# A change to a kernel

A Trainium2 kernel in Tile. Each change is traced through the code before it is run; then its result is given, and at the end why.

## The inputs

From the reference program:

~~~python
D_MODEL = 1024
BATCH = 1
SEQ = 512
DEPTH = 2
EXPAND = 2
D_INNER = EXPAND * D_MODEL
CHUNK = 128
NORM_EPS = 1e-6
S5_WIDTH = D_INNER // 2
S5_GROUP = 16
S5_GROUPS = S5_WIDTH // S5_GROUP
S5_STATE = 64
SSD_WIDTH = D_INNER - S5_WIDTH
SSD_HEAD_DIM = 64
SSD_HEADS = SSD_WIDTH // SSD_HEAD_DIM
SSD_GROUPS = 2
SSD_REP = SSD_HEADS // SSD_GROUPS
SSD_STATE = 128
SSD_CONV = 4
SSD_CONV_DIM = SSD_WIDTH + 2 * SSD_GROUPS * SSD_STATE
AB_PROJ = D_INNER + S5_WIDTH + SSD_CONV_DIM + SSD_HEADS
RET_HEADS = 4
RET_QK_DIM = D_MODEL // RET_HEADS
RET_V_DIM = D_INNER // RET_HEADS
RET_PROJ = 2 * RET_HEADS * RET_QK_DIM + 2 * D_INNER
ROPE_BASE = 10000.0
N_EVEN = (DEPTH + 1) // 2
N_ODD = DEPTH // 2
kernel_name = 's5_ssd_retention_hybrid'
F32 = jnp.float32
_first_inputs = setup_inputs
_narrow_inputs = setup_inputs
~~~

The reference program's inputs, by name, type and shape:

~~~text
x: float32 [1, 512, 1024]
layer_norm_w: float32 [2, 1024]
ab_w_in: float32 [1, 1024, 4624]
s5_lam_re: float32 [1, 64, 64]
s5_lam_im: float32 [1, 64, 64]
s5_log_dt: float32 [1, 64]
s5_b_re: float32 [1, 64, 64, 16]
s5_b_im: float32 [1, 64, 64, 16]
s5_c_re: float32 [1, 64, 16, 64]
s5_c_im: float32 [1, 64, 16, 64]
s5_d: float32 [1, 1024]
s5_glu_w: float32 [1, 1024, 1024]
s5_glu_b: float32 [1, 1024]
ssd_conv_w: float32 [1, 4, 1536]
ssd_conv_b: float32 [1, 1536]
ssd_dt_bias: float32 [1, 16]
ssd_a_log: float32 [1, 16]
ssd_d: float32 [1, 16]
ssd_norm_w: float32 [1, 1024]
ab_w_out: float32 [1, 2048, 1024]
ret_w_in: float32 [1, 1024, 6144]
ret_gn_w: float32 [1, 2048]
ret_gn_b: float32 [1, 2048]
ret_w_out: float32 [1, 2048, 1024]
final_norm_w: float32 [1024]
~~~

## The kernel

This version passes the check below. Parts that the changes do not touch are left out, as marked.

~~~python
# ... lines 1 to 5 stand in the diff
from concourse import mybir
from concourse.masks import make_identity
from concourse._compat import with_exitstack
F32 = mybir.dt.float32
F32R = mybir.dt.float32r
I32 = mybir.dt.int32
AF = mybir.ActivationFunctionType
ALU = mybir.AluOpType
P = 128
SEQ = 512
D = 1024
KD = D // P
EPS = 1e-6
# ... lines 19 to 24 stand in the diff
LN2_LO = -2.12194440e-4
TWO_PI_1 = 6.28125
TWO_PI_2 = 0.0019350051879882812
TWO_PI_3 = 2.0 * math.pi - 6.28125 - 0.0019350051879882812
@with_exitstack
def trunk_kernel(ctx: ExitStack, tc: tile.TileContext, a: dict, out: bass.AP, dbg=None):
    nc = tc.nc
# ... lines 32 to 38 stand in the diff
    def acc(name):
        return pp.tile([P, 512], F32, name=name, tag="acc", bufs=4)
    def aux(name):
        return pp.tile([P, 512], F32, name=name, tag="aux", bufs=4)
    def dump(key, ap):
        if dbg is not None and key in dbg:
            sp.dma_start(dbg[key], ap)
    def const(name, shape, src=None):
        t = cp.tile(shape, F32, name=name)
# ... lines 48 to 60 stand in the diff
        ks = list(ks)
        for i, k in enumerate(ks):
            pe.matmul(ps, wh[:, k, :], xh[k], start=start and i == 0, stop=False)
            pe.matmul(ps, wh[:, k, :], xl[k], start=False, stop=False)
            pe.matmul(ps, wl[:, k, :], xh[k], start=False, stop=stop and i == len(ks) - 1)
# ... lines 66 to 72 stand in the diff
    vec.memset(ones, 1.0)
    def rsqrt_small(y, ss, n, name):
        ms = sm.tile([P, 4], F32, name=name + "ms", tag="rs_ms", bufs=2)
        vec.tensor_scalar(ms, ss, 1.0 / n, EPS, op0=ALU.mult, op1=ALU.add)
        yi = sm.tile([P, 4], I32, name=name + "yi", tag="rs_yi", bufs=2)
        vec.tensor_scalar(yi, ms.bitcast(I32), 1, None, op0=ALU.logical_shift_right)
        vec.tensor_scalar(yi, yi, -1.0, 1597463007.0, op0=ALU.mult, op1=ALU.add)
        cur = yi.bitcast(F32)
        for it in range(3):
            t = sm.tile([P, 4], F32, name=f"{name}t{it}", tag="rs_t", bufs=2)
# ... lines 83 to 86 left out
    def rstd(sqs, n, name, tmp, bc):
        ps = aux(name + "ps")
        for c in range(NC4):
            for i, s in enumerate(sqs):
                pe.matmul(ps[:, c:c + 1], s[:, c * P:(c + 1) * P], ones[:, 0:1],
                          start=i == 0, stop=i == len(sqs) - 1)
        y = sm.tile([P, 4], F32, name=name + "y", tag="rs_y", bufs=4)
        rsqrt_small(y, ps[:, 0:4], n, name)
        if bc is None:
            return y
        vec.tensor_tensor(tmp.rearrange("p (c l) -> p c l", c=NC4),
                          ident.unsqueeze(1).broadcast_to([P, NC4, P]),
                          y.unsqueeze(2).broadcast_to([P, NC4, P]), op=ALU.mult)
        pb = aux(name + "pb")
        pe.matmul(pb, ones, tmp, start=True, stop=True)
        act.activation(bc, pb, AF.Copy)
        return y
    def t(name, dt=F32):
# ... lines 105 to 143 stand in the diff
        v = sv.tile(sA, F32, name="dt_v")
        vec.tensor_tensor(v, ps_v[:, 0:64].rearrange("p (c h) -> p c h", c=NC4),
                          hpar[:, 0, :].unsqueeze(1).broadcast_to(sA), op=ALU.add)
        e = sv.tile(sA, F32, name="dt_e")
        vec.scalar_tensor_tensor(e, v, -1.0, v, op0=ALU.mult, op1=ALU.max)
        act.activation(e, e, AF.Exp, scale=-1.0)
        ea = sv.tile([P, 16], F32, name="ea")
        act.activation(ea, hpar[:, 1, :], AF.Exp)
        s_ = sv.tile(sA, F32, name="dt_s")
        vec.tensor_scalar(s_, e, 2.0, None, op0=ALU.add)
        vec.reciprocal(s_, s_)
        vec.tensor_tensor(s_, s_, e, op=ALU.mult)
        z = sv.tile(sA, F32, name="dt_z")
        vec.tensor_tensor(z, s_, s_, op=ALU.mult)
        q = sv.tile(sA, F32, name="dt_q")
        vec.tensor_scalar(q, z, 1.0 / 15, None, op0=ALU.mult)
        for n in (13, 11, 9, 7, 5, 3):
            vec.scalar_tensor_tensor(q, q, 1.0 / n, z, op0=ALU.add, op1=ALU.mult)
        vec.scalar_tensor_tensor(q, q, 1.0, s_, op0=ALU.add, op1=ALU.mult)
        vec.tensor_scalar(v, v, 0.0, None, op0=ALU.max)
        dtn = sv.tile(sA, F32, name="dtn")
        vec.scalar_tensor_tensor(dtn, q, 2.0, v, op0=ALU.mult, op1=ALU.add)
        da = sv.tile(sA, F32, name="da")
# ... lines 167 to 174 stand in the diff
        aT = t("aT")[0:16].rearrange("p (c l) -> p c l", c=NC4)
# ... lines 176 to 201 stand in the diff
            cs = slice(c * P, (c + 1) * P)
            ps_cb = aux(f"cb{c}")
            for gr in range(2):
                pe.matmul(ps_cb[:, gr * P:(gr + 1) * P], bT[gr][:, cs], cT[gr][:, cs], start=True, stop=True)
# ... lines 206 to 218 stand in the diff
                    pe.transpose(ps_b[:, gr * P:(gr + 1) * P], bT[gr][:, cs], ident)
                bn = sv.tile([P, 2, P], F32, name=f"bn{c}", tag="bn", bufs=2)
# ... lines 221 to 244 stand in the diff
                    nprev = t(f"prev{c}{gr}")
                    if c == 0:
                        act.activation(nprev, ps_s, AF.Copy)
                    else:
                        vec.tensor_tensor(nprev.rearrange("p (h d) -> p h d", d=64),
                                          prev[gr].rearrange("p (h d) -> p h d", d=64),
                                          cd.unsqueeze(2).broadcast_to([P, 8, 64]), op=ALU.mult)
                        vec.tensor_tensor(nprev, nprev, ps_s, op=ALU.add)
                if c > 0:
                    act.activation(abc, abc, AF.Exp)
                    pool.tensor_tensor(abc, abc, cT[gr][:, cs].unsqueeze(1).broadcast_to([P, 8, P]), op=ALU.mult)
                ps_y = aux(f"y{c}{gr}")
                for pr in range(4):
# ... lines 258 to 264 stand in the diff
                    m = 4 * gr + pr
                    vec.scalar_tensor_tensor(yb[m][:, cs], xbc[m][:, cs], chp[:, 0, m:m + 1],
# ... lines 267 to 299 stand in the diff
                m = 4 * gr + i
                vec.scalar_tensor_tensor(yb[m], yb[m], chp[:, 1, m:m + 1], rg, op0=ALU.mult, op1=ALU.mult)
                h, lo = t(f"ybh{m}", F32R), t(f"ybl{m}", F32R)
# ... lines 303 to 344 stand in the diff
        t1, t2 = conj_tmp
        eng.tensor_tensor(t1, xr, yr, op=ALU.mult)
        eng.tensor_tensor(t2, xi, yi, op=ALU.mult)
        eng.tensor_tensor(orr, t1, t2, op=ALU.subtract)
        eng.tensor_tensor(t1, xr, yi, op=ALU.mult)
        eng.tensor_tensor(t2, xi, yr, op=ALU.mult)
        eng.tensor_tensor(oi, t1, t2, op=ALU.add)
    def s5_params(lctx, sv, cp, fp):
        W = 64
        cnt = [0]
        def s(name=None, w=W):
            cnt[0] += 1
            return sv.tile([P, w], F32, name=f"s5s{cnt[0]}", tag="s5s", bufs=14)
        pr = sv.tile([P, 3, W], F32, name="s5p")
        sp.dma_start(pr, a["s5p"])
        def exp_parts(x):
# ... lines 361 to 364 left out
            vec.tensor_scalar(n, n, MAGIC, None, op0=ALU.subtract)
# ... lines 366 to 379 left out
        vec.tensor_tensor(dt, em, sf, op=ALU.add)
# ... lines 381 to 384 left out
        vec.tensor_tensor(xa, lr, dt, op=ALU.mult)
        sf, em = exp_parts(xa)
        mag = s()
        vec.tensor_tensor(mag, em, sf, op=ALU.add)
        em1 = s()
        vec.scalar_tensor_tensor(em1, sf, -1.0, em, op0=ALU.add, op1=ALU.add)
        th = s()
        vec.tensor_tensor(th, li, dt, op=ALU.mult)
        n = s()
        vec.tensor_scalar(n, th, 0.5 / math.pi, MAGIC, op0=ALU.mult, op1=ALU.add)
        vec.tensor_scalar(n, n, MAGIC, None, op0=ALU.subtract)
# ... lines 396 to 402 left out
        vec.tensor_tensor(zz, hh, hh, op=ALU.mult)
        qq = sv.tile([P, 2 * W], F32, name="s5qq")
        vec.tensor_scalar(qq, zz, 1.0 / math.factorial(13), None, op0=ALU.mult)
        for k in (11, 9, 7, 5, 3):
            sg = 1.0 if (k // 2) % 2 == 0 else -1.0
            vec.scalar_tensor_tensor(qq, qq, sg / math.factorial(k), zz, op0=ALU.add, op1=ALU.mult)
        vec.scalar_tensor_tensor(qq, qq, 1.0, hh, op0=ALU.add, op1=ALU.mult)
        sh, ch = qq[:, 0:W], qq[:, W:]
# ... lines 411 to 414 left out
        vec.scalar_tensor_tensor(st, sh, 2.0, ch, op0=ALU.mult, op1=ALU.mult)
        vec.tensor_tensor(pw[:, 1, 1, :], st, mag, op=ALU.mult)
        vec.scalar_tensor_tensor(nr, sh, -2.0, sh, op0=ALU.mult, op1=ALU.mult)
        vec.tensor_tensor(nr, nr, mag, op=ALU.mult)
        vec.tensor_tensor(nr, nr, em1, op=ALU.add)
        vec.tensor_scalar(pw[:, 1, 0, :], nr, 1.0, None, op0=ALU.add)
        den, t1, t2 = s(), s(), s()
        vec.tensor_tensor(den, lr, lr, op=ALU.mult)
        vec.tensor_tensor(t1, li, li, op=ALU.mult)
        vec.tensor_tensor(den, den, t1, op=ALU.add)
        vec.reciprocal(den, den)
        cf = sv.tile([P, 2, W], F32, name="s5cf")
        ai = pw[:, 1, 1, :]
        vec.tensor_tensor(t1, nr, lr, op=ALU.mult)
        vec.tensor_tensor(t2, ai, li, op=ALU.mult)
        vec.tensor_tensor(t1, t1, t2, op=ALU.add)
        vec.tensor_tensor(cf[:, 0, :], t1, den, op=ALU.mult)
        vec.tensor_tensor(t1, ai, lr, op=ALU.mult)
        vec.tensor_tensor(t2, nr, li, op=ALU.mult)
        vec.tensor_tensor(t1, t1, t2, op=ALU.subtract)
# ... lines 435 to 437 left out
        for lo_, n_ in ((1, 1), (2, 2), (4, 4)):
            base = pw[:, lo_, :, :]
            sh_ = [P, n_, W]
            cmul(vec, (pw[:, lo_ + 1:lo_ + 1 + n_, 0, :], pw[:, lo_ + 1:lo_ + 1 + n_, 1, :]),
                 (pw[:, 1:1 + n_, 0, :], pw[:, 1:1 + n_, 1, :]),
                 (base[:, 0, :].unsqueeze(1).broadcast_to(sh_), base[:, 1, :].unsqueeze(1).broadcast_to(sh_)),
                 sh_, "pw", (cm1[:, 0:n_, :], cm2[:, 0:n_, :]))
        al = f0(fp, "s5al", [P, 8, 2, 32])
        sb = [P, 8, 32]
        cmul(vec, (al[:, :, 0, :], al[:, :, 1, :]),
             (pw[:, 1:9, 0, 32:64], pw[:, 1:9, 1, 32:64]),
             (cf[:, 0, 32:64].unsqueeze(1).broadcast_to(sb), cf[:, 1, 32:64].unsqueeze(1).broadcast_to(sb)),
             sb, "al", (cm1[:, :, 0:32], cm2[:, :, 0:32]))
        al_d = dp.tile([8, 2, P, 32], F32, name="al_d")
        sp.dma_start(al_d.rearrange("k c q f -> q (k c) f"), al.rearrange("p k c f -> p (k c) f"))
        a8 = sv.tile([P, 2, 2, 32], F32, name="s5a8")
# ... lines 454 to 457 left out
        dump("pw", pw), dump("cf", cf)
        return dict(pw=pw, al_d=al_d, cf=cf, a8=a8)
    def f0(fp, name, shape):
        return fp.tile(shape, F32, name=name, tag="f")
    def s5_early(s5, f):
        kd = dp.tile([4, P, 2, 256], F32, name="kd")
        zt = f("s5z", [P, 2, P])
        pool.memset(zt, 0.0)
# ... lines 466 to 472 stand in the diff
        for j in range(4):
            U = f(f"U{j}", [P, 16, NK])
            for tt in range(T5):
                sp.dma_start(U[16 * tt:16 * tt + 16],
                             u_d[tt, 256 * j:256 * j + 256, :].rearrange("(g c) k -> c g k", c=16))
            Us.append(U)
            alt, bt = [], []
            for c in range(2):
                al = f(f"al{j}{c}", [P, 2, 16, 32])
                for tt in range(T5):
                    src = s5["al_d"][T5 - 1 - tt, c, :, :].rearrange("(h g) f -> h g f", h=2)[:, 16 * j:16 * j + 16, :]
                    sp.dma_start(al[16 * tt:16 * tt + 16].rearrange("p h g f -> p h (g f)"),
                                 src.rearrange("h g f -> h (g f)").partition_broadcast(16))
                b = f(f"b{j}{c}", [P, 2, 16, 32])
                sp.dma_start(b, a["s5bP"][j, c])
                alt.append(al), bt.append(b)
            pss = [aux(f"S{j}{c}") for c in range(2)]
            for par in range(2):
                gs = slice(8 * par, 8 * par + 8)
                Pt = f(f"P{j}{par}", [P, 8, 2, 2, 32])
                for c, (i0, i1, op) in enumerate((((0, 0), (1, 1), ALU.subtract), ((0, 1), (1, 0), ALU.add))):
                    tm = f(f"tm{j}{par}{c}", [P, 2, 2, 8, 32])
                    eng = pool if c else vec
                    eng.tensor_tensor(tm[:, 0], alt[i0[0]][:, :, gs, :], bt[i0[1]][:, :, gs, :], op=ALU.mult)
                    eng.tensor_tensor(tm[:, 1], alt[i1[0]][:, :, gs, :], bt[i1[1]][:, :, gs, :], op=ALU.mult)
                    eng.tensor_tensor(Pt[:, :, c, :, :].rearrange("p g h f -> p h g f"), tm[:, 0], tm[:, 1], op=op)
                for i in range(8):
                    for c in range(2):
                        pe.matmul(pss[c][64 * par:64 * par + 64, i * NK:(i + 1) * NK],
                                  Pt[:, i, c].rearrange("p h f -> p (h f)"), U[:, 8 * par + i, :],
                                  start=True, stop=True)
# ... lines 504 to 509 stand in the diff
            m2 = sv.tile([P, 2, 32], F32, name=f"sn{k}", tag="sm2", bufs=2)
            vec.tensor_tensor(m2[:, 0], a8[:, 1, 0], X[:, 1, :, k], op=ALU.mult)
            vec.tensor_tensor(m2[:, 1], a8[:, 1, 1], X[:, 0, :, k], op=ALU.mult)
# ... lines 513 to 588 stand in the diff
                sp.dma_start(u.rearrange("p (t k) -> p t k", t=T5),
                             u_d[:, (2 * j + par) * P:(2 * j + par + 1) * P, :].rearrange("t c k -> c t k"))
                uj.append(u.rearrange("p (t k) -> p t k", t=T5))
            yp = [t(f"yp{j}{par}") for par in range(2)]
# ... lines 593 to 599 stand in the diff
                        uj[par][:, 4 * th:4 * th + 4, :], chp[:, 2, 2 * j + par:2 * j + par + 1],
                        ps_t.rearrange("p (t r k) -> p t r k", t=4, r=2)[:, :, par, :], op0=ALU.mult, op1=ALU.add)
            for par in range(2):
                y = t(f"y5{j}{par}")
                act.activation(y.rearrange("p (k t) -> p t k", t=T5),
                               yp[par].rearrange("p (t k) -> p t k", t=T5), AF.Gelu_apprx_tanh)
# ... lines 606 to 616 stand in the diff
        dect = []
        for h in range(4):
            d = tt_(f"dect{h}")
            sp.dma_start(d, a["dect"][h])
            dect.append(d)
        hh, hl, sq = [], [], []
# ... lines 623 to 635 stand in the diff
        vec.tensor_copy(rnat, y_)
        vec.tensor_tensor(cosT, cosT, rbc, op=ALU.mult)
        vec.tensor_tensor(sinT, sinT, rbc, op=ALU.mult)
        def proj(src, name):
            ps = acc(name)
            mm3(ps, ld_w(src, name), hh, hl)
            return ps
        def rot(h, which):
            pe_, po_ = (proj(a["w_qk"][h, which, i], f"qk{h}{which}{i}") for i in range(2))
            r = []
            for i, (x0, x1, op) in enumerate(((pe_, po_, ALU.subtract), (po_, pe_, ALU.add))):
                t1, t2 = tt_(f"rt{h}{which}{i}"), tt_(f"ru{h}{which}{i}")
                vec.tensor_tensor(t1, x0, cosT, op=ALU.mult)
                vec.tensor_tensor(t2, x1, sinT, op=ALU.mult)
                pool.tensor_tensor(t1, t1, t2, op=op)
                r.append(t1)
            return r
        def qkv(h):
            q = rot(h, 0)
# ... lines 655 to 666 stand in the diff
                        kk = 2 * qd + i
                        pe.matmul(ps[c], hh[kk][:, cs], wh[:, i, :], start=kk == 0, stop=False)
                        pe.matmul(ps[c], hh[kk][:, cs], wl[:, i, :], start=False, stop=False)
                        pe.matmul(ps[c], hl[kk][:, cs], wh[:, i, :], start=False, stop=kk == KD - 1)
            v = []
            for c in range(NC4):
                x = tt_(f"v{h}{c}s")
                mu = sm.tile([P, 1], F32, name=f"mu{h}{c}", tag="mu", bufs=4)
                act.activation(x, ps[c], AF.Identity, scale=rnat[:, c:c + 1], accum_out=mu)
                vec.tensor_scalar(mu, mu, -1.0 / 512, None, op0=ALU.mult)
                vec.tensor_scalar(x, x, mu, None, op0=ALU.add)
                v.append(x)
            sc = []
            for s in range(NC4):
                n = SEQ - s * P
                x = tt_(f"sc{h}{s}")
                pss = aux(f"sc{h}{s}p")
# ... lines 684 to 686 left out
                sc.append(x)
            o, sqs = [], []
            for vt in range(4):
                pso = aux(f"o{h}{vt}p")
# ... lines 691 to 696 left out
                act.activation(sx, x, AF.Square)
                if vt:
                    pool.tensor_tensor(sqs[0], sqs[0], sx, op=ALU.add)
                o.append(x), sqs.append(sx)
            ro, dgo = tt_(f"ro{h}"), tt_(f"dgo{h}")
            rstd(sqs[:1], 512, f"rso{h}", dgo, ro)
# ... lines 703 to 706 left out
        def gate(h, o):
            yh, yl = [], []
            for vt in range(4):
                m = 4 * h + vt
                ps = proj(a["w_g"][m], f"g{m}")
                g = tt_(f"g{m}s")
                vec.tensor_tensor(g, ps, rbc, op=ALU.mult)
                act.activation(g, g, AF.Silu)
                vec.scalar_tensor_tensor(g, o[vt], gnp[:, 1, m:m + 1], g, op0=ALU.add, op1=ALU.mult)
                th, tl = t(f"yh{m}", F32R), t(f"yl{m}", F32R)
                split(g, th, tl)
                yh.append(th), yl.append(tl)
            return yh, yl
        def outp(hf, yh, yl, done):
# ... lines 721 to 727 stand in the diff
        g0 = gate(0, o0)
        o2 = qkv(2)
        g1 = gate(1, o1)
        o3 = qkv(3)
        outp(0, g0[0] + g1[0], g0[1] + g1[1], lambda m: None)
        g2 = gate(2, o2)
        g3 = gate(3, o3)
        fin = [[tt_(f"fin{c}{i}") for i in range(2)] for c in range(NC4)]
        sqf = []
        def done(m):
            s = tt_(f"fs{m}")
            act.activation(s, hT[m], AF.Square)
            if m:
                pool.tensor_tensor(sqf[0], sqf[0], s, op=ALU.add)
            sqf.append(s)
            pst = aux(f"ft{m}")
            for c in range(NC4):
# ... lines 745 to 751 stand in the diff
            for i in range(2):
                (vec.tensor_scalar(fin[c][i], fin[c][i], rf[:, c:c + 1], None, op0=ALU.mult) if i else
                 act.activation(fin[c][i], fin[c][i], AF.Identity, scale=rf[:, c:c + 1]))
                sp.dma_start(out[c * P:(c + 1) * P, i * 512:(i + 1) * 512], fin[c][i])
    with ExitStack() as l0:
        layer0(l0)
    with ExitStack() as l1:
# ... lines 759 to 762 left out
def _layout(i):
    x = np.asarray
    r = {}
    r["xT"] = x(i["x"])[0].T.reshape(KD, P, SEQ)
    r["lnw"] = x(i["layer_norm_w"]).reshape(2, KD, P).transpose(2, 0, 1)
    w = x(i["ab_w_in"])[0]
    r["w_za"] = _tiles(w[:, 0:1024], KD, 8)
    r["w_zb"] = _tiles(w[:, 1024:2048], KD, 8)
    r["w_u"] = _tiles(w[:, 2048:3072], KD, 8)
    r["w_xbc"] = _tiles(w[:, 3072:4608], KD, 12)
    wd = np.zeros((D, P), np.float32)
    wd[:, 0:16] = w[:, 4608:4624]
    r["w_dt"] = _tiles(wd, KD, 1)[0]
    cw = x(i["ssd_conv_w"])[0].reshape(4, 12, P).transpose(2, 1, 0)
    cb = x(i["ssd_conv_b"])[0].reshape(12, P).T[:, :, None]
# ... lines 778 to 782 left out
    par = np.stack([x(i["s5_lam_re"])[0], x(i["s5_lam_im"])[0],
                    np.broadcast_to(x(i["s5_log_dt"])[0][:, None], (64, 64))])
    pa = par.reshape(3, 4, 2, 8, 64).transpose(2, 4, 0, 1, 3).reshape(P, 3, 32)
    pb = par.reshape(3, 64, 2, 32).transpose(2, 1, 0, 3).reshape(P, 3, 32)
# ... lines 787 to 804 left out
    th = (np.arange(SEQ, dtype=np.float32)[None, :] * ang[:, None]).astype(np.float64)
# ... lines 806 to 826 left out
~~~

## The check

Each version is built for the chip and then run in the instruction-level simulator with its race detector on. The run must end, and the outputs must be finite and agree with the reference within bounds. A version can fail by a data race, a semaphore race, a deadlock, NaN or inf, wrong values, a read of memory that it has not written, or a refusal by the build. The simulator fills memory that was never written with NaN and refuses most reads of bytes that still belong to an earlier tile. Tile gives a tile its slot at its first write; tiles of one tag take their slots in the order in which the code first writes them, while other ready work may be reordered; a deadlock over slots is found when the kernel is built.

## Change 1, to the kernel above

~~~diff
--- before.py
+++ after.py
@@ -1,5 +1,5 @@
 import math
-from contextlib import ExitStack
+from contextlib import ExitStack, contextmanager
 import numpy as np
 import concourse.bass as bass
 import concourse.tile as tile
@@ -19,6 +19,7 @@
 NC4 = SEQ // P
 T5 = 8
 NK = SEQ // T5
+TB, FB, QB = 43, 11, 40
 MAGIC = 12582912.0
 LOG2E = 1.4426950408889634
 LN2_HI = 0.693359375
@@ -32,7 +33,7 @@
     vec, act, pool, pe, sp = nc.vector, nc.scalar, nc.gpsimd, nc.tensor, nc.sync
     cp = ctx.enter_context(tc.tile_pool(name="cp", bufs=1))
     wp = ctx.enter_context(tc.tile_pool(name="wp", bufs=2))
-    tp = ctx.enter_context(tc.tile_pool(name="tp", bufs=40))
+    tp = ctx.enter_context(tc.tile_pool(name="tp", bufs=TB))
     sm = ctx.enter_context(tc.tile_pool(name="sm", bufs=1))
     pp = ctx.enter_context(tc.tile_pool(name="pp", bufs=4, space=bass.MemoryType.PSUM))
     dp = ctx.enter_context(tc.tile_pool(name="dp", bufs=1, space=bass.MemoryType.DRAM))
@@ -48,13 +49,26 @@
         if src is not None:
             sp.dma_start(t, src)
         return t
+    wcount = [0]
+    @contextmanager
+    def rank(v):
+        old = tc.cur_priority
+        tc.cur_priority = v
+        yield
+        tc.cur_priority = old
+    def rank_w():
+        wcount[0] += 1
+        return rank(-2000000 + 20 * wcount[0])
+    def rank_e():
+        return rank(-1000000 + 20 * wcount[0])
     def ld_w(src, name):
         raw = wp.tile([P, KD, P], F32, name=name + "w", tag="raw", bufs=3)
         sp.dma_start(raw, src)
         h = wp.tile([P, KD, P], F32R, name=name + "h", tag="wh", bufs=2)
         lo = wp.tile([P, KD, P], F32R, name=name + "l", tag="wl", bufs=2)
-        act.activation(h, raw, AF.Copy)
-        vec.tensor_tensor(lo, raw, h.bitcast(F32), op=ALU.subtract)
+        with rank_w():
+            act.activation(h, raw, AF.Copy)
+            vec.tensor_tensor(lo, raw, h.bitcast(F32), op=ALU.subtract)
         return h, lo
     def mm3(ps, w, xh, xl, ks=range(KD), start=True, stop=True):
         wh, wl = w
@@ -66,7 +80,7 @@
     def split(src, th, tl):
         act.activation(th, src, AF.Copy)
         vec.tensor_tensor(tl, src, th.bitcast(F32), op=ALU.subtract)
-    lnw = const("lnw", [P, 2, KD], a["lnw"])
+    lnw = const("lnw", [P, 2, KD])
     ident = cp.tile([P, P], F32, name="ident")
     make_identity(nc, ident)
     ones = cp.tile([P, P], F32, name="ones")
@@ -105,39 +119,62 @@
         return tp.tile([P, SEQ], dt, name=name, tag="t")
     hT = []
     def layer0(lctx):
-        fp = lctx.enter_context(tc.tile_pool(name="fp", bufs=12))
+        fp = lctx.enter_context(tc.tile_pool(name="fp", bufs=FB))
         cv = lctx.enter_context(tc.tile_pool(name="cv", bufs=2))
         xp = lctx.enter_context(tc.tile_pool(name="xp", bufs=1))
         sv = lctx.enter_context(tc.tile_pool(name="sv", bufs=1))
         def f(name, shape, dt=F32):
             return fp.tile(shape, dt, name=name, tag="f")
         xh, xl, sq = [], [], []
-        for k in range(KD):
-            x = t(f"x{k}")
-            sp.dma_start(x, a["xT"][k])
-            w = lnw[:, 0, k:k + 1]
-            h, lo, s = t(f"xh{k}", F32R), t(f"xl{k}", F32R), t(f"xs{k}")
-            act.activation(h, x, AF.Identity, scale=w)
-            vec.scalar_tensor_tensor(lo, x, w, h.bitcast(F32), op0=ALU.mult, op1=ALU.subtract)
-            act.activation(s, x, AF.Square)
-            xh.append(h), xl.append(lo), sq.append(s)
         def proj(src, name):
             ps = acc(name)
             mm3(ps, ld_w(src, name), xh, xl)
             return ps
+        w0 = ld_w(a["w_u"][0], "u0")
+        xs = []
+        with rank(-1500000):
+            for k in range(KD):
+                x = t(f"x{k}")
+                sp.dma_start(x, a["xT"][k])
+                xs.append(x)
+            sp.dma_start(lnw, a["lnw"])
+            for k in range(KD):
+                w = lnw[:, 0, k:k + 1]
+                h, lo = t(f"xh{k}", F32R), t(f"xl{k}", F32R)
+                act.activation(h, xs[k], AF.Identity, scale=w)
+                vec.scalar_tensor_tensor(lo, xs[k], w, h.bitcast(F32), op0=ALU.mult, op1=ALU.subtract)
+                xh.append(h), xl.append(lo)
+        for k in range(KD):
+            act.activation(xs[k], xs[k], AF.Square)
+            if k:
+                pool.tensor_tensor(xs[0], xs[0], xs[k], op=ALU.add)
+        rbc = cp.tile([P, SEQ], F32, name="rbc0")
+        dg = t("dg0")
+        rstd(xs[:1], D, "rs0", dg, rbc)
         tri = const("tri", [P, P], a["tri"])
         cvw = const("cvw", [P, 12, 5], a["cvw"])
         hpar = const("hpar", [P, 2, 16], a["hpar"])
         chp = const("chp", [P, 4, KD], a["chp"])
+        u_d = dp.tile([T5, D, NK], F32, name="u_d")
+        for m in range(8):
+            if m:
+                ps = proj(a["w_u"][m], f"u{m}")
+            else:
+                ps = acc("u0")
+                mm3(ps, w0, xh, xl)
+            with rank_e():
+                us = t(f"us{m}")
+                vec.tensor_tensor(us.rearrange("p (t k) -> p t k", t=T5),
+                                  ps.rearrange("p (k t) -> p t k", t=T5),
+                                  rbc.rearrange("p (k t) -> p t k", t=T5), op=ALU.mult)
+                sp.dma_start(u_d[:, m * P:(m + 1) * P, :].rearrange("t c k -> c t k"),
+                             us.rearrange("p (t k) -> p t k", t=T5))
+        s5 = s5_params(lctx, sv, cp, fp)
         ps_dt = proj(a["w_dt"], "dt")
-        rbc = cp.tile([P, SEQ], F32, name="rbc0")
-        dg = t("dg0")
-        for c in range(1, KD):
-            pool.tensor_tensor(sq[0], sq[0], sq[c], op=ALU.add)
-        rstd(sq[:1], D, "rs0", dg, rbc)
         sA = [P, NC4, 16]
         vT = t("vT")[0:16]
-        vec.tensor_tensor(vT, ps_dt[0:16], rbc[0:16], op=ALU.mult)
+        with rank_e():
+            vec.tensor_tensor(vT, ps_dt[0:16], rbc[0:16], op=ALU.mult)
         ps_v = aux("ps_v")
         for c in range(NC4):
             pe.transpose(ps_v[:, c * 16:(c + 1) * 16], vT[:, c * P:(c + 1) * P], ident[0:16, 0:16])
@@ -167,8 +204,8 @@
         vec.scalar_tensor_tensor(da, dtn, -1.0, ea.unsqueeze(1).broadcast_to(sA), op0=ALU.mult, op1=ALU.mult)
         ps_a = aux("ps_a")
         pe.matmul(ps_a[:, 0:64], tri, da.rearrange("p c h -> p (c h)"), start=True, stop=True)
-        acs = sv.tile(sA, F32, name="acs")
-        vec.tensor_copy(acs.rearrange("p c h -> p (c h)"), ps_a[:, 0:64])
+        nacs = sv.tile(sA, F32, name="nacs")
+        vec.tensor_scalar(nacs.rearrange("p c h -> p (c h)"), ps_a[:, 0:64], -1.0, None, op0=ALU.mult)
         ps_at = aux("ps_at")
         for c in range(NC4):
             pe.matmul(ps_at[0:16, c * P:(c + 1) * P], da[:, c, :], tri, start=True, stop=True)
@@ -176,26 +213,34 @@
         vec.tensor_copy(aT.rearrange("p c l -> p (c l)"), ps_at[0:16])
         at_d = dp.tile([NC4, 16, P], F32, name="at_d")
         sp.dma_start(at_d.rearrange("c h l -> h c l"), aT)
-        dump("acs", acs), dump("dtn", dtn)
-        xsb = xp.tile([P, KD, SEQ], F32, name="xsb", tag="big")
+        dump("dtn", dtn)
+        s5_early(s5, f)
+        X, U = s5_state(s5, f, xp, sv, u_d)
         xbc = []
         for m in range(12):
             ps = proj(a["w_xbc"][m], f"xbc{m}")
-            pad = cv.tile([P, SEQ + 3], F32, name=f"pad{m}", tag="pad")
-            pool.memset(pad[:, 0:3], 0.0)
-            vec.tensor_tensor(pad[:, 3:], ps, rbc, op=ALU.mult)
-            g = xsb[:, m, :] if m < 8 else t(f"cva{m}")
+            with rank_e():
+                pad = cv.tile([P, SEQ + 3], F32, name=f"pad{m}", tag="pad")
+                pool.memset(pad[:, 0:3], 0.0)
+                vec.tensor_tensor(pad[:, 3:], ps, rbc, op=ALU.mult)
+            g = t(f"cva{m}")
             act.activation(g, pad[:, 0:SEQ], AF.Identity, scale=cvw[:, m, 0:1], bias=cvw[:, m, 4:5])
             for j in range(1, 4):
                 vec.scalar_tensor_tensor(g, pad[:, j:j + SEQ], cvw[:, m, j:j + 1], g,
                                          op0=ALU.mult, op1=ALU.add)
             act.activation(g, g, AF.Silu)
             xbc.append(g)
-            if m == 2:
-                s5 = s5_params(lctx, sv, cp, fp)
         dump("xs0", xbc[0]), dump("xs11", xbc[11])
         bT, cT = xbc[8:10], xbc[10:12]
-        s5_early(s5, f)
+        s5_scan(s5, X, sv)
+        z_d = dp.tile([16, P, SEQ], F32, name="z_d")
+        for w, o in ((a["w_zb"], 0), (a["w_za"], 8)):
+            for m in range(8):
+                ps = proj(w[m], f"z{o + m}")
+                with rank_e():
+                    zt = t(f"z{o + m}s")
+                    vec.tensor_tensor(zt, ps, rbc, op=ALU.mult)
+                    sp.dma_start(z_d[o + m], zt)
         yb = [t(f"yb{m}") for m in range(8)]
         prev = [None, None]
         for c in range(NC4):
@@ -206,13 +251,6 @@
             cbm = sv.tile([P, 2, P], F32, name=f"cbm{c}", tag="cbm", bufs=2)
             vec.tensor_tensor(cbm, ps_cb[:, 0:256].rearrange("p (g l) -> p g l", g=2),
                               tri.unsqueeze(1).broadcast_to([P, 2, P]), op=ALU.mult)
-            xdt = f(f"xdt{c}", [P, 16, 64])
-            for hf in range(2):
-                ps_x = aux(f"px{c}{hf}")
-                for i in range(4):
-                    pe.transpose(ps_x[:, i * P:(i + 1) * P], xbc[4 * hf + i][:, cs], ident)
-                vec.tensor_tensor(xdt[:, 8 * hf:8 * hf + 8, :], ps_x.rearrange("p (h d) -> p h d", d=64),
-                                  dtn[:, c, 8 * hf:8 * hf + 8].unsqueeze(2).broadcast_to([P, 8, 64]), op=ALU.mult)
             if c < NC4 - 1:
                 ps_b = aux(f"pb{c}")
                 for gr in range(2):
@@ -221,24 +259,33 @@
                 act.activation(bn.rearrange("p g l -> p (g l)"), ps_b[:, 0:256], AF.Copy)
             for gr in range(2):
                 hs = slice(8 * gr, 8 * gr + 8)
+                xdt = t(f"xdt{c}{gr}").rearrange("p (h d) -> p h d", d=64)
+                ps_x = aux(f"px{c}{gr}")
+                for i in range(4):
+                    pe.transpose(ps_x[:, i * P:(i + 1) * P], xbc[4 * gr + i][:, cs], ident)
+                vec.tensor_tensor(xdt, ps_x.rearrange("p (h d) -> p h d", d=64),
+                                  dtn[:, c, hs].unsqueeze(2).broadcast_to([P, 8, 64]), op=ALU.mult)
                 abc = f(f"abc{c}{gr}", [P, 8, P])
                 sp.dma_start(abc, at_d[c, hs, :].partition_broadcast(P))
                 dec = f(f"dec{c}{gr}", [P, 8, P])
                 for i in range(8):
-                    vec.tensor_scalar(dec[:, i, :], abc[:, i, :], acs[:, c, 8 * gr + i:8 * gr + i + 1], 0.0,
-                                      op0=ALU.subtract, op1=ALU.min)
-                act.activation(dec, dec, AF.Exp)
+                    b_ = nacs[:, c, 8 * gr + i:8 * gr + i + 1]
+                    if gr == 0:
+                        act.activation(dec[:, i, :], abc[:, i, :], AF.Abs, bias=b_)
+                    else:
+                        vec.tensor_scalar(dec[:, i, :], abc[:, i, :], b_, 0.0, op0=ALU.add, op1=ALU.min)
+                act.activation(dec, dec, AF.Exp, scale=-1.0 if gr == 0 else 1.0)
                 vec.tensor_tensor(dec, dec, cbm[:, gr, :].unsqueeze(1).broadcast_to([P, 8, P]), op=ALU.mult)
                 nprev = None
                 if c < NC4 - 1:
                     ds = sv.tile([P, 8], F32, name=f"ds{c}{gr}", tag="ds", bufs=2)
                     cd = sv.tile([P, 8], F32, name=f"cd{c}{gr}", tag="cd", bufs=2)
-                    vec.tensor_tensor(ds, abc[:, :, P - 1], acs[:, c, hs], op=ALU.subtract)
+                    vec.tensor_tensor(ds, abc[:, :, P - 1], nacs[:, c, hs], op=ALU.add)
                     act.activation(ds, ds, AF.Exp)
                     if c > 0:
                         act.activation(cd, abc[:, :, P - 1], AF.Exp)
                     xds = t(f"xds{c}{gr}")
-                    pool.tensor_tensor(xds.rearrange("p (h d) -> p h d", d=64), xdt[:, hs, :],
+                    pool.tensor_tensor(xds.rearrange("p (h d) -> p h d", d=64), xdt,
                                        ds.unsqueeze(2).broadcast_to([P, 8, 64]), op=ALU.mult)
                     ps_s = aux(f"st{c}{gr}")
                     pe.matmul(ps_s, bn[:, gr, :], xds, start=True, stop=True)
@@ -258,7 +305,7 @@
                     for hh in range(2):
                         i = 2 * pr + hh
                         o = ps_y[64 * hh:64 * hh + 64, pr * P:(pr + 1) * P]
-                        pe.matmul(o, xdt[:, 8 * gr + i, :], dec[:, i, :], start=True, stop=c == 0)
+                        pe.matmul(o, xdt[:, i, :], dec[:, i, :], start=True, stop=c == 0)
                         if c > 0:
                             pe.matmul(o, prev[gr][:, 64 * i:64 * i + 64], abc[:, i, :], start=False, stop=True)
                 for pr in range(4):
@@ -267,33 +314,19 @@
                                              ps_y[:, pr * P:(pr + 1) * P], op0=ALU.mult, op1=ALU.add)
                 prev[gr] = nprev
         dump("yb0", yb[0]), dump("yb5", yb[5])
-        u_d = dp.tile([T5, D, NK], F32, name="u_d")
-        for m in range(8):
-            ps = proj(a["w_u"][m], f"u{m}")
-            us = t(f"us{m}")
-            vec.tensor_tensor(us.rearrange("p (t k) -> p t k", t=T5),
-                              ps.rearrange("p (k t) -> p t k", t=T5),
-                              rbc.rearrange("p (k t) -> p t k", t=T5), op=ALU.mult)
-            sp.dma_start(u_d[:, m * P:(m + 1) * P, :].rearrange("t c k -> c t k"),
-                         us.rearrange("p (t k) -> p t k", t=T5))
-        X, U = s5_scan(s5, f, xp, sv, u_d)
-        for gr in range(2):
-            for i in range(4):
-                m = 4 * gr + i
-                ps = proj(a["w_zb"][m], f"zb{m}")
-                zt = t(f"zb{m}s")
-                vec.tensor_tensor(zt, ps, rbc, op=ALU.mult)
-                act.activation(zt, zt, AF.Silu)
-                pool.tensor_tensor(yb[m], yb[m], zt, op=ALU.mult)
         ybh, ybl = [], []
         for gr in range(2):
             sqs = []
             for i in range(4):
-                s = t(f"ybs{gr}{i}")
-                act.activation(s, yb[4 * gr + i], AF.Square)
+                m = 4 * gr + i
+                zt = t(f"zb{m}r")
+                sp.dma_start(zt, z_d[m])
+                act.activation(zt, zt, AF.Silu)
+                pool.tensor_tensor(yb[m], yb[m], zt, op=ALU.mult)
+                act.activation(zt, yb[m], AF.Square)
                 if i:
-                    pool.tensor_tensor(sqs[0], sqs[0], s, op=ALU.add)
-                sqs.append(s)
+                    pool.tensor_tensor(sqs[0], sqs[0], zt, op=ALU.add)
+                sqs.append(zt)
             rg, dgg = t(f"rg{gr}"), t(f"dgg{gr}")
             rstd(sqs[:1], 512, f"rsg{gr}", dgg, rg)
             for i in range(4):
@@ -303,42 +336,43 @@
                 split(yb[m], h, lo)
                 ybh.append(h), ybl.append(lo)
         dump("ybn0", yb[0])
+        y5 = s5_out(s5, f, t, sv, u_d, X, U, chp)
+        dump("y50", y5[0]), dump("y55", y5[5])
         for m in range(KD):
             ps = acc(f"ob{m}")
             mm3(ps, ld_w(a["w_o0"][m, 1], f"ob{m}"), ybh, ybl)
-            x = t(f"xr{m}")
-            sp.dma_start(x, a["xT"][m])
-            vec.tensor_tensor(x, ps, x, op=ALU.add)
-            hT.append(x)
-        za = []
-        for m in range(8):
-            ps = proj(a["w_za"][m], f"za{m}")
-            zt = t(f"za{m}s")
-            vec.tensor_tensor(zt, ps, rbc, op=ALU.mult)
-            act.activation(zt, zt, AF.Silu)
-            za.append(zt)
-        y5 = s5_out(s5, f, t, sv, u_d, X, U, chp)
-        dump("y50", y5[0]), dump("y55", y5[5])
-        y5h, y5l = [], []
+            with rank_e():
+                x = t(f"xr{m}")
+                sp.dma_start(x, a["xT"][m])
+                vec.tensor_tensor(x, ps, x, op=ALU.add)
+                hT.append(x)
+        y5h, y5l, za = [], [], []
         for m in range(8):
             h, lo = t(f"y5h{m}", F32R), t(f"y5l{m}", F32R)
             split(y5[m], h, lo)
             y5h.append(h), y5l.append(lo)
+        for m in range(8):
+            zt = t(f"za{m}r")
+            sp.dma_start(zt, z_d[8 + m])
+            act.activation(zt, zt, AF.Silu)
+            pool.tensor_tensor(zt, zt, y5[m], op=ALU.mult)
+            za.append(zt)
         yah, yal = [], []
         for m in range(8):
             ps = acc(f"gl{m}")
             mm3(ps, ld_w(a["w_glu"][m], f"gl{m}"), y5h, y5l)
-            sg = t(f"sg{m}")
-            act.activation(sg, ps, AF.Sigmoid, bias=chp[:, 3, m:m + 1])
-            pool.tensor_tensor(za[m], za[m], y5[m], op=ALU.mult)
-            vec.tensor_tensor(sg, sg, za[m], op=ALU.mult)
-            h, lo = t(f"yah{m}", F32R), t(f"yal{m}", F32R)
-            split(sg, h, lo)
+            with rank_e():
+                sg = t(f"sg{m}")
+                act.activation(sg, ps, AF.Sigmoid, bias=chp[:, 3, m:m + 1])
+                vec.tensor_tensor(sg, sg, za[m], op=ALU.mult)
+                h, lo = t(f"yah{m}", F32R), t(f"yal{m}", F32R)
+                split(sg, h, lo)
             yah.append(h), yal.append(lo)
         for m in range(KD):
             ps = acc(f"oa{m}")
             mm3(ps, ld_w(a["w_o0"][m, 0], f"oa{m}"), yah, yal)
-            vec.tensor_tensor(hT[m], hT[m], ps, op=ALU.add)
+            with rank_e():
+                vec.tensor_tensor(hT[m], hT[m], ps, op=ALU.add)
             dump(f"h{m}", hT[m])
     def cmul(eng, o, x, y, shape, name, conj_tmp):
         (orr, oi), (xr, xi), (yr, yi) = o, x, y
@@ -466,7 +500,7 @@
         for j in range(4):
             sp.dma_start(kd[j, :, :, 0:P], zt)
         s5["kd"] = kd
-    def s5_scan(s5, f, xp, sv, u_d):
+    def s5_state(s5, f, xp, sv, u_d):
         X = xp.tile([P, 2, 32, NK], F32, name="X", tag="big")
         pool.memset(X[:, :, :, 0:1], 0.0)
         Us = []
@@ -504,6 +538,8 @@
             for c in range(2):
                 act.activation(X[:, c, 8 * j:8 * j + 8, 1:NK],
                                pss[c].rearrange("p (g k) -> p g k", k=NK)[:, :, 0:NK - 1], AF.Copy)
+        return X, Us
+    def s5_scan(s5, X, sv):
         a8 = s5["a8"]
         for k in range(1, NK - 1):
             m1 = sv.tile([P, 2, 32], F32, name=f"sm{k}", tag="sm1", bufs=2)
@@ -513,76 +549,86 @@
             vec.tensor_tensor(m1, a8[:, 0], X[:, :, :, k], op=ALU.mult)
             vec.tensor_tensor(m2, m2, X[:, :, :, k + 1], op=ALU.add)
             vec.tensor_tensor(X[:, :, :, k + 1], m1, m2, op=ALU.add)
-        dump("X", X)
-        return X, Us
     def s5_out(s5, f, t, sv, u_d, X, Us, chp):
         pw, kd, cf = s5["pw"], s5["kd"], s5["cf"]
-        sA = [P, 32, 16]
-        bA, ct = f("s5bA", [P, 2, 32, 16]), f("s5c", [P, 2, 32, 16])
-        sp.dma_start(bA, a["s5bA"])
-        sp.dma_start(ct, a["s5c"])
-        c0 = cf[:, 0, 0:32].unsqueeze(2).broadcast_to(sA)
-        c1 = cf[:, 1, 0:32].unsqueeze(2).broadcast_to(sA)
-        cm = f("s5cm", [P, 2, 32, 16])
-        bd = []
-        for ci, (x0, x1, op) in enumerate(((bA[:, 0], bA[:, 1], ALU.subtract), (bA[:, 1], bA[:, 0], ALU.add))):
-            d = f(f"s5bd{ci}", [P, 32, 32])
-            pool.memset(d, 0.0)
-            vec.tensor_tensor(cm[:, 0], c0, x0, op=ALU.mult)
-            vec.tensor_tensor(cm[:, 1], c1, x1, op=ALU.mult)
-            for par in range(2):
-                q = slice(64 * par, 64 * par + 64)
-                vec.tensor_tensor(d[q, :, 16 * par:16 * par + 16], cm[q, 0], cm[q, 1], op=op)
-            bd.append(d)
+        sH = [P, 16, 16]
+        bAh, ct, nct, bd = [], [], [], []
+        for ci in range(2):
+            x, y = t(f"s5bA{ci}"), t(f"s5ct{ci}")
+            x, y = (q.rearrange("p (g c) -> p g c", c=16) for q in (x, y))
+            sp.dma_start(x, a["s5bA"][:, ci])
+            sp.dma_start(y, a["s5c"][:, ci])
+            bAh.append(x), ct.append(y)
         nct = t("nct").rearrange("p (g c) -> p g c", c=16)
-        vec.tensor_scalar(nct, ct[:, 0], -1.0, None, op0=ALU.mult)
+        vec.tensor_scalar(nct, ct[0], -1.0, None, op0=ALU.mult)
+        cm = t("s5cm").rearrange("p (i g c) -> p i g c", i=2, c=16)
+        for gh in range(2):
+            gl = slice(16 * gh, 16 * gh + 16)
+            c0 = cf[:, 0, gl].unsqueeze(2).broadcast_to(sH)
+            c1 = cf[:, 1, gl].unsqueeze(2).broadcast_to(sH)
+            for ci, op in enumerate((ALU.subtract, ALU.add)):
+                d = t(f"s5bd{gh}{ci}").rearrange("p (g c) -> p g c", c=32)
+                pool.memset(d, 0.0)
+                vec.tensor_tensor(cm[:, 0], c0, bAh[ci][:, gl], op=ALU.mult)
+                vec.tensor_tensor(cm[:, 1], c1, bAh[1 - ci][:, gl], op=ALU.mult)
+                for par in range(2):
+                    q = slice(64 * par, 64 * par + 64)
+                    vec.tensor_tensor(d[q, :, 16 * par:16 * par + 16], cm[q, 0], cm[q, 1], op=op)
+                bd.append(d)
         y5 = []
         for j in range(4):
             O = []
             ps_k = aux(f"K{j}")
-            for hf in range(2):
-                gs = slice(8 * j + 4 * hf, 8 * j + 4 * hf + 4)
-                o = f(f"O{j}{hf}", [P, 4, 2, T5, 16])
-                tm = f(f"ot{j}{hf}", [P, 2, 4, T5 * 16])
-                sh = [P, 4, T5, 16]
+            for qt in range(4):
+                gs = slice(8 * j + 2 * qt, 8 * j + 2 * qt + 2)
+                o = t(f"O{j}{qt}").rearrange("p (g c l) -> p g c l", g=2, c=2)
+                sh = [P, 2, T5, 16]
                 def cb(x):
                     return x.unsqueeze(2).broadcast_to(sh)
                 def pb(c):
                     return pw[:, 0:T5, c, gs].rearrange("p k g -> p g k").unsqueeze(3).broadcast_to(sh)
-                for c, (x0, x1, p0, p1) in enumerate(((ct[:, 0, gs], ct[:, 1, gs], 0, 1),
-                                                      (nct[:, gs], ct[:, 1, gs], 1, 0))):
+                for c, (x0, x1, p0, p1) in enumerate(((ct[0][:, gs], ct[1][:, gs], 0, 1),
+                                                      (nct[:, gs], ct[1][:, gs], 1, 0))):
+                    tm = t(f"ot{j}{qt}{c}").rearrange("p (i g l) -> p i g l", i=2, g=2)
+                    eng = pool if c else vec
                     tv = [tm[:, i].rearrange("p g (k c) -> p g k c", c=16) for i in range(2)]
-                    for gg in range(4):
-                        pool.tensor_tensor(tv[0][:, gg], cb(x0)[:, gg], pb(p0)[:, gg], op=ALU.mult)
-                        pool.tensor_tensor(tv[1][:, gg], cb(x1)[:, gg], pb(p1)[:, gg], op=ALU.mult)
-                    pool.tensor_tensor(o[:, :, c].rearrange("p g k c -> p g (k c)"), tm[:, 0], tm[:, 1], op=ALU.subtract)
+                    eng.tensor_tensor(tv[0], cb(x0), pb(p0), op=ALU.mult)
+                    eng.tensor_tensor(tv[1], cb(x1), pb(p1), op=ALU.mult)
+                    eng.tensor_tensor(o[:, :, c], tm[:, 0], tm[:, 1], op=ALU.subtract)
                 O.append(o)
-                for q in range(4):
+                for i in range(2):
+                    q, hf = 2 * (qt % 2) + i, qt // 2
+                    gp = 8 * j + 4 * hf + q
                     for c in range(2):
-                        pe.matmul(ps_k[32 * q:32 * q + 32, hf * P:(hf + 1) * P], bd[c][:, 8 * j + 4 * hf + q, :],
-                                  o[:, q, c].rearrange("p k c -> p (k c)"), start=c == 0, stop=c == 1)
+                        pe.matmul(ps_k[32 * q:32 * q + 32, hf * P:(hf + 1) * P], bd[2 * (gp // 16) + c][:, gp % 16, :],
+                                  o[:, i, c], start=c == 0, stop=c == 1)
             ks = sv.tile([P, 2, P], F32, name=f"ks{j}", tag="ks", bufs=2)
             act.activation(ks.rearrange("p g l -> p (g l)"), ps_k[:, 0:256], AF.Copy)
             sp.dma_start(kd[j, :, :, P:], ks)
-            Tp = [f(f"T{j}{hf}", [P, 8, P]) for hf in range(2)]
-            for hf in range(2):
+            Tp = []
+            for qt in range(4):
+                x = t(f"T{j}{qt}").rearrange("p (q l) -> p q l", l=P)
+                hf, q0 = qt // 2, 64 * (qt % 2)
                 for tt in range(T5):
-                    src = kd[j, :, hf, P - 16 * tt:2 * P - 16 * tt].rearrange("(q c) l -> c q l", c=16)
-                    sp.dma_start(Tp[hf][16 * tt:16 * tt + 16], src)
-            ysb = f(f"ysb{j}", [P, T5, 8, 16])
+                    src = kd[j, q0:q0 + 64, hf, P - 16 * tt:2 * P - 16 * tt].rearrange("(q c) l -> c q l", c=16)
+                    sp.dma_start(x[16 * tt:16 * tt + 16], src)
+                Tp.append(x)
+            ysb = [t(f"ysb{j}{th}").rearrange("p (t i c) -> p t i c", t=4, c=16) for th in range(2)]
             for hf in range(2):
                 ps_y = aux(f"Y{j}{hf}")
                 for i in range(4):
                     gp = 8 * j + 4 * hf + i
+                    qt = 2 * hf + i // 2
                     for par in range(2):
                         q = slice(64 * par, 64 * par + 64)
                         dst = ps_y[q, i * P:(i + 1) * P]
-                        pe.matmul(dst, Us[j][:, 8 * par + 4 * hf + i, :], Tp[hf][:, 2 * i + par, :], start=True, stop=False)
                         for c in range(2):
-                            pe.matmul(dst, X[q, c, gp, :], O[hf][q, i, c].rearrange("p k c -> p (k c)"),
-                                      start=False, stop=c == 1)
-                act.activation(ysb[:, :, 4 * hf:4 * hf + 4, :],
-                               ps_y.rearrange("p (i t c) -> p t i c", i=4, t=T5), AF.Copy)
+                            pe.matmul(dst, X[q, c, gp, :], O[qt][q, i % 2, c], start=c == 0, stop=False)
+                        pe.matmul(dst, Us[j][:, 8 * par + 4 * hf + i, :], Tp[qt][:, 2 * (i % 2) + par, :],
+                                  start=False, stop=True)
+                for th in range(2):
+                    act.activation(ysb[th][:, :, 4 * hf:4 * hf + 4, :],
+                                   ps_y.rearrange("p (i t c) -> p t i c", i=4, t=T5)[:, 4 * th:4 * th + 4], AF.Copy)
             uj = []
             for par in range(2):
                 u = t(f"ur{j}{par}")
@@ -593,7 +639,7 @@
             for th in range(2):
                 ps_t = aux(f"Yt{j}{th}")
                 for i in range(4):
-                    pe.transpose(ps_t[:, i * P:(i + 1) * P], ysb[:, 4 * th + i].rearrange("p i c -> p (i c)"), ident)
+                    pe.transpose(ps_t[:, i * P:(i + 1) * P], ysb[th][:, i].rearrange("p i c -> p (i c)"), ident)
                 for par in range(2):
                     vec.scalar_tensor_tensor(
                         yp[par].rearrange("p (t k) -> p t k", t=T5)[:, 4 * th:4 * th + 4, :],
@@ -606,11 +652,13 @@
                 y5.append(y)
         return y5
     def layer1(lctx):
-        tq = lctx.enter_context(tc.tile_pool(name="tq", bufs=40))
+        tq = lctx.enter_context(tc.tile_pool(name="tq", bufs=QB))
         def tt_(name, dt=F32):
             return tq.tile([P, SEQ], dt, name=name, tag="t2")
         gnp = const("gnp", [P, 2, 16], a["gnp"])
-        fnw = const("fnw", [P, D], a["fnw"])
+        fnw = [tt_(f"fnw{i}") for i in range(2)]
+        for i in range(2):
+            sp.dma_start(fnw[i], a["fnw"][:, i * 512:(i + 1) * 512])
         cosT, sinT = tt_(f"cosT"), tt_(f"sinT")
         sp.dma_start(cosT, a["cosT"])
         sp.dma_start(sinT, a["sinT"])
@@ -623,13 +671,14 @@
         for k in range(KD):
             w = lnw[:, 1, k:k + 1]
             h, lo, s = t(f"hh{k}", F32R), t(f"hl{k}", F32R), t(f"hs{k}")
-            act.activation(h, hT[k], AF.Identity, scale=w)
-            vec.scalar_tensor_tensor(lo, hT[k], w, h.bitcast(F32), op0=ALU.mult, op1=ALU.subtract)
+            with rank_e():
+                act.activation(h, hT[k], AF.Identity, scale=w)
+                vec.scalar_tensor_tensor(lo, hT[k], w, h.bitcast(F32), op0=ALU.mult, op1=ALU.subtract)
             act.activation(s, hT[k], AF.Square)
             if k:
                 pool.tensor_tensor(sq[0], sq[0], s, op=ALU.add)
             hh.append(h), hl.append(lo), sq.append(s)
-        rbc = cp.tile([P, SEQ], F32, name="rbc1")
+        rbc = tt_("rbc1")
         dg = tt_(f"dg1")
         rnat = cp.tile([P, 4], F32, name="rnat")
         y_ = rstd(sq[:1], D, "rs1", dg, rbc)
@@ -655,12 +704,8 @@
             k = rot(h, 1)
             ps = [acc(f"v{h}{c}") for c in range(NC4)]
             for qd in range(4):
-                raw = wp.tile([P, 2, 512], F32, name=f"v{h}{qd}w", tag="raw", bufs=3)
-                sp.dma_start(raw, a["w_v"][h, qd])
-                wh = wp.tile([P, 2, 512], F32R, name=f"v{h}{qd}h", tag="wh", bufs=2)
-                wl = wp.tile([P, 2, 512], F32R, name=f"v{h}{qd}l", tag="wl", bufs=2)
-                act.activation(wh, raw, AF.Copy)
-                vec.tensor_tensor(wl, raw, wh.bitcast(F32), op=ALU.subtract)
+                wh, wl = (q.rearrange("p k m -> p (k m)").rearrange("p (i n) -> p i n", n=512)
+                          for q in ld_w(a["w_v"][h, qd].rearrange("p i (j m) -> p (i j) m", m=P), f"v{h}{qd}"))
                 for c in range(NC4):
                     cs = slice(c * P, (c + 1) * P)
                     for i in range(2):
@@ -721,7 +766,8 @@
             for m in range(KD):
                 ps = acc(f"out{hf}{m}")
                 mm3(ps, ld_w(a["w_o1"][m, hf], f"out{hf}{m}"), yh, yl)
-                vec.tensor_tensor(hT[m], hT[m], ps, op=ALU.add)
+                with rank_e():
+                    vec.tensor_tensor(hT[m], hT[m], ps, op=ALU.add)
                 done(m)
         o0 = qkv(0)
         o1 = qkv(1)
@@ -745,7 +791,7 @@
                 pe.transpose(pst[:, c * P:(c + 1) * P], hT[m][:, c * P:(c + 1) * P], ident)
             for c in range(NC4):
                 vec.tensor_tensor(fin[c][m // 4][:, (m % 4) * P:(m % 4 + 1) * P], pst[:, c * P:(c + 1) * P],
-                                  fnw[:, m * P:(m + 1) * P], op=ALU.mult)
+                                  fnw[m // 4][:, (m % 4) * P:(m % 4 + 1) * P], op=ALU.mult)
         outp(1, g2[0] + g3[0], g2[1] + g3[1], done)
         rf = rstd(sqf[:1], D, "rsf", None, None)
         for c in range(NC4):
~~~

### Trace

1. Hunks in order.
- Imports, and `TB, FB, QB = 43, 11, 40`: tag "t" grows to 43 slots, tag "f" drops to 11.
- `rank` helpers set `tc.cur_priority`; the `ld_w` split is ranked.
- The `lnw` DMA moves into layer0.
- x is squared in place; `rbc` and the u projections (`u_d`) move to the front.
- `acs` becomes `nacs`.
- `s5_early` and `s5_state` precede xbc; `xsb` is removed, all `cva` use "t".
- z projections spill to `z_d`; `xdt` is per group in "t".
- Decay uses Abs for gr 0.
- Order of `ob`, `y5`, `za` changes.
- `s5_out` moves from "f" to "t", quarters replace halves, `ps_y` matmuls are reordered.
- layer1: `fnw` and `rbc` move to "t2"; v weights go through `ld_w`.

2. First writes. `sp.dma_start(lnw, a["lnw"])` is traced before `act.activation(h, xs[k], ..., scale=w)`. The in-place Square follows both readers of `xs[k]` in trace order. `z_d[0..7]` (zb) and `z_d[8..15]` (za) are written before `zb{m}r` reads `z_d[m]` and `za{m}r` reads `z_d[8 + m]`. `u_d` is complete before `s5_state`. Every moved read has its writer.

3. SBUF per partition, layer0. "t": 43×2048 = 88064. wp: 7×4096 = 28672. "f": 11×4096 = 45056. X: 16384. `pad`: 2×2060, about 4160 padded. Sum 182336. Before: 81920 + 28672 + 49152 + 16384 + 4160 = 180288. cp loses `fnw` (4096) and `rbc1` (2048) and sv is partly unprinted, so layer0 grows by 2048 at most; the total cannot be formed. Layer1: 88064 + 81920 + 28672 = 198656, up 6144, offset by the same 6144 leaving cp.

4. Can tag "f" deadlock at 11 slots? `U0..U3` live until `s5_out`. At j=3: four U, `al`×2, `b`×2, one `Pt`, one `tm` = 10. `s5al` and `s5z` are released after their DMAs. In the SSD loop: four U plus `abc`, `dec` = 6. The count stays under 11.

5. Tag "t" at 43, in write order.
- z loop: `xh`/`xl` 16 + `cva` 12 + one `zt` = 29. The z projections are the last readers of `xh`/`xl` and need no later "t" tile.
- SSD: `cva` 12, `yb` up to 8, `prev` 3, `xdt`, `xds` = 25.
- `s5_out` at j=3: `ybh`/`ybl` 16 (held for `ob`), `ct` 2, `nct` 1, `bd` 2 to 4, six earlier `y5`, `O` 4, `T` 4, `ysb` 2 = 39 at most. `O` and `T` are released before `ur`, `yp`.
- `ob`: 16 + 8 + 8 = 32. Then `hT` 8, `y5` 8, `y5h/l` 16, `za` 8 = 40, with `y5[m]` freed by each `za` product.
- `gl` at m=7: 8 + 16 + `yah/yal` 16 + `sg` + `za7` = 42.

The peak is 42 of 43.

6. Tag "t2" at 40. New residents: `fnw` 2, `rbc1` 1, beside `cosT`, `sinT`, `dect` 4: nine. Worst printed point, `qkv(2)`: `o0` is released by `gate(0)`, `o1` 4, q/k 4, v 4, sc 4, o 4, squares 2, about 31. At the end `fin` 8 plus transients. Parts of lines 684 to 706 are left out, but the margin is nine.

7. Tag "acc". `ps_dt` is released by the `vT` multiply, which needs only `rbc`, already made. `w0` holds one of two "wh" slots until `mm3(ps, w0, ...)`, which precedes the next `ld_w` use. No cycle forms.

8. Decay values. `abc[l', i, l]` is the cumulative sum at l, `nacs` its negative at l'. With `da` ≤ 0, the difference is ≤ 0 where l ≥ l', so exp(−|d|) = exp(min(d, 0)) there. Elsewhere `cbm` carries the `tri` mask and exp(−|d|) is finite. The Trainium skill, ScalarE: Activation LUTs, gives func(scale·in + bias) with a per-partition bias and lists abs in the sets. `ds = abc + nacs` equals the old subtraction. `xdt[:, i, :]` now holds head 8·gr+i.

9. `s5_out` indices. `bd` is appended gh-major: index 2·gh+ci, read as `bd[2 * (gp // 16) + c][:, gp % 16, :]`. For j=2, qt=3, i=1: q=3, hf=1, gp=23, and `gs` = 22:24 with i=1 gives 23; the tile is `bd[2+c][:, 7]`. ci=0 gives c0·b0 − c1·b1, ci=1 gives c0·b1 + c1·b0, as before. `ps_k` groups open and close one after another, per quadrant. `T`: old index 2i+par over kd rows 16·(2i+par); new qt = 2hf + i//2, row offset 64·(i//2), index 2(i%2)+par. For i=3, par=1: 64 + 48 = 112 = 16·7. `ysb[th][:, i]` is t = 4th+i. The pool operands `cb`, `pb`, `tm` are all SBUF. Indices agree.

10. `ps_y` accumulation. i=0, par=0: `X[0:64]` matmul with start, second X matmul, then the K=128 `Us` matmul with stop, into partitions 0:64, columns 0:128. par=1 repeats on partitions 64:128. i=1 starts again: the Trainium skill, PSUM — Partial Sum Buffer, states that a first matmul clears bits over bank × written quadrants and keeps data. The group of i=0 is finished by then, so its sums survive.

11. Do two row tiles now write one bank unguarded? The same page warns that different row tiles cannot use one bank at the same time, and that two such writes into one bank × quadrant raise the collision. `X[q]` and `O[q]` start at partition 0 for par=0 and 64 for par=1: two row tiles, one `ps_y` bank. Sequence: X0, X0, U, X64, X64, U, X0. A full 128-row `Us` matmul lies between every change of row tile, including across i and hf. The two row tiles also write different quadrants (0–1 against 2–3). The measured collision concerns row tiles of one tiling mode in one quadrant, which does not arise. One adjacency is new in direction: X64 followed by U on the same `dst`; U uses all rows, including those of X64, so it is not a disjoint tile. The Trainium skill, TensorE: Matmul & The Clock Gate, states that matmuls start and end in program order.

12. Priorities. No matmul lies inside a `rank` block in `s5_out`. Ranked blocks allocate "t" (`us`, `z..s`, `xr`, `sg`), and first writes within a tag keep code order, so the counts of step 5 hold. The `xr{m}` DMA takes a slot, with 32 in use. `s5_scan` updates X after `s5_state` writes it, and `s5_out` is traced later. "big" now holds X alone, which removes the old wait on `xsb`.

13. v weights. `[P, 2, 512]` viewed as `p (i j) m` is `[P, 8, 128]`, matching `raw`; the flat view back to `[P, 2, 512]` restores the layout. `fnw[m // 4]` at m=5 reads columns 128:256 of half 1, which is column 640 = 5·128.

14. Weighing. No certain fault was found. The possible ones are SBUF space (totals roughly unchanged, step 3), a slot deadlock (42 of 43 and 10 of 11), and the reordered `ps_y` group. The riskiest reordered access is the `ps_y` write from alternating row tiles, closed by their writing different quadrants (0–1 against 2–3). The version is expected to pass.

Verdict before the run: it passes the check (chance of passing: 62 in 100).

### Result

The version passed the check.

## Why change 1 passed

A near version produced NaN or inf:

~~~text
NonfiniteError: dt.float32@abc00_2512_set:[[1024, 128], [1, 128]]_acted has 3278 nonfinite elements, 20.00732421875%
~~~

From that version to this one:

~~~diff
--- before.py
+++ after.py
@@ -63,13 +63,11 @@
         return rank(-1000000 + 20 * wcount[0])
     def ld_w(src, name):
-        with rank_w():
-            return ld_w_(src, name)
-    def ld_w_(src, name):
         raw = wp.tile([P, KD, P], F32, name=name + "w", tag="raw", bufs=3)
         sp.dma_start(raw, src)
         h = wp.tile([P, KD, P], F32R, name=name + "h", tag="wh", bufs=2)
         lo = wp.tile([P, KD, P], F32R, name=name + "l", tag="wl", bufs=2)
-        act.activation(h, raw, AF.Copy)
-        vec.tensor_tensor(lo, raw, h.bitcast(F32), op=ALU.subtract)
+        with rank_w():
+            act.activation(h, raw, AF.Copy)
+            vec.tensor_tensor(lo, raw, h.bitcast(F32), op=ALU.subtract)
         return h, lo
     def mm3(ps, w, xh, xl, ks=range(KD), start=True, stop=True):
@@ -272,7 +270,11 @@
                 dec = f(f"dec{c}{gr}", [P, 8, P])
                 for i in range(8):
-                    act.activation(dec[:, i, :], abc[:, i, :], AF.Exp, bias=nacs[:, c, 8 * gr + i:8 * gr + i + 1])
-                vec.scalar_tensor_tensor(dec, dec, 1.0, cbm[:, gr, :].unsqueeze(1).broadcast_to([P, 8, P]),
-                                         op0=ALU.min, op1=ALU.mult)
+                    b_ = nacs[:, c, 8 * gr + i:8 * gr + i + 1]
+                    if gr == 0:
+                        act.activation(dec[:, i, :], abc[:, i, :], AF.Abs, bias=b_)
+                    else:
+                        vec.tensor_scalar(dec[:, i, :], abc[:, i, :], b_, 0.0, op0=ALU.add, op1=ALU.min)
+                act.activation(dec, dec, AF.Exp, scale=-1.0 if gr == 0 else 1.0)
+                vec.tensor_tensor(dec, dec, cbm[:, gr, :].unsqueeze(1).broadcast_to([P, 8, P]), op=ALU.mult)
                 nprev = None
                 if c < NC4 - 1:
~~~

The most fragile place is the SSD decay. The code forms d = `abc[:, i, :]` + `nacs` over the whole 128×128 block. With `da` ≤ 0, d ≤ 0 on the causal half and d ≥ 0 on the half that `tri` is meant to mask.

The near version ran `act.activation(dec[:, i, :], abc[:, i, :], AF.Exp, bias=nacs[...])` on the raw d and clamped afterwards with `op0=ALU.min`. Exp overflowed first. The message names `abc00` (c=0, gr=0) and one head's slice, `[[1024, 128], [1, 128]]`. It counts 3278 of 16384 elements, which fits within the 8128 of the masked half, where they likely lie. The deciding rule comes from the message: a nonfinite activation result stops the run, whatever a later instruction would do with it. Whether the later `min` would have made this harmless on a chip is not run.

This version bounds the argument before Exp. Group 0 uses `AF.Abs, bias=b_` and then `scale=-1.0`; group 1 uses `op0=ALU.add, op1=ALU.min` against `0.0`. The argument is never positive, so the Exp result is at most 1, and both forms equal exp(d) where d ≤ 0. The original kernel had the same protection in `op0=ALU.subtract, op1=ALU.min`.

The trace in hindsight. The forecast was right. Step 8 decided it: exp(−|d|) stays finite on the masked half. Step 14 ranked `ps_y` riskiest, while the near run failed at the decay.

Step 5 is false in "`gl` at m=7 … = 42" and "peak is 42 of 43". `y5h`/`y5l` are dead once the `gl7` matmuls end, before `sg7` is written; the peak is 40, at m=6 (8+16+14+`sg6`+`za7`). Step 14 repeats the false 42. Step 11 is false in "One adjacency is new": X0 followed by U on the same `dst` is new too, making two.

Steps 3, 6 and 8 (`tri`) rested on left-out lines. The result settles space and slot deadlock; the `ps_y` order on a chip is not run.

To carry over. When a change moves or fuses the clamp around an Exp of a difference that is masked afterwards, check that the argument is bounded before the Exp on the masked elements too; a `min` after it leaves inf on the way.
